# A change to a kernel

A Trainium2 kernel in Tile for eight cores. Each change is traced through the code before it is run; then its result is given, and at the end why.

## The inputs

From the reference program:

~~~python
D_MODEL = 1024
BATCH = 1
SEQ = 512
DEPTH = 4
N_MIXERS = 3
GRID_W = 64
D_FF = -(-8 * D_MODEL // (3 * 256)) * 256
NORM_EPS = 1e-6
NEG_INF = -1e30
QBLK = 128
A_GROUPS = ((128, 1), (512, 4), (2048, 16))
A_NG = len(A_GROUPS)
A_HEAD_DIM = 64
A_HEADS = D_MODEL // A_HEAD_DIM
A_QKV = 3 * A_NG * A_HEADS * A_HEAD_DIM
B_HEAD_DIM = 128
B_HEADS = D_MODEL // B_HEAD_DIM
B_KV_HEADS = 2
B_ROPE_THETA = 10000.0
B_QKV = (B_HEADS + 2 * B_KV_HEADS) * B_HEAD_DIM
C_HEADS = 16
C_Q_LORA = 384
C_KV_LORA = 256
C_NOPE = 64
C_ROPE = 32
C_V = 64
C_ROPE_THETA = 10000.0
C_IN = C_Q_LORA + C_KV_LORA + C_ROPE
N_A = (DEPTH + 2) // 3
N_B = (DEPTH + 1) // 3
N_C = DEPTH // 3
kernel_name = 'hybrid_dilated_axial_mla_encoder'
_drawn_inputs = setup_float32
def setup_float32(seed: int = 0) -> dict:
    key = jax.random.key(0)
    ks = jax.random.split(key, 20)
    f32 = jnp.float32
    def w(k, shape, fan_in):
        return jax.random.normal(k, shape, f32) * (fan_in ** -0.5)
    def g(k, shape):
        return 1.0 + 0.05 * jax.random.normal(k, shape, f32)
    return {
        'x': jax.random.normal(ks[0], (BATCH, SEQ, D_MODEL), f32),
        'norm_mix_pre': g(ks[1], (DEPTH, D_MODEL)),
        'norm_mix_post': g(ks[2], (DEPTH, D_MODEL)),
        'norm_ffn_pre': g(ks[3], (DEPTH, D_MODEL)),
        'norm_ffn_post': g(ks[4], (DEPTH, D_MODEL)),
        'ffn_wg': w(ks[5], (DEPTH, D_MODEL, D_FF), D_MODEL),
        'ffn_wu': w(ks[6], (DEPTH, D_MODEL, D_FF), D_MODEL),
        'ffn_wd': w(ks[7], (DEPTH, D_FF, D_MODEL), D_FF),
        'a_wqkv': w(ks[8], (N_A, D_MODEL, A_QKV), D_MODEL),
        'a_wo': w(ks[9], (N_A, A_HEADS * A_HEAD_DIM, D_MODEL), A_HEADS * A_HEAD_DIM),
        'b_wqkv': w(ks[10], (N_B, D_MODEL, B_QKV), D_MODEL),
        'b_qnorm': g(ks[11], (N_B, B_HEAD_DIM)),
        'b_knorm': g(ks[12], (N_B, B_HEAD_DIM)),
        'b_wo': w(ks[13], (N_B, B_HEADS * B_HEAD_DIM, D_MODEL), B_HEADS * B_HEAD_DIM),
        'c_win': w(ks[14], (N_C, D_MODEL, C_IN), D_MODEL),
        'c_qnorm': g(ks[15], (N_C, C_Q_LORA)),
        'c_kvnorm': g(ks[16], (N_C, C_KV_LORA)),
        'c_wuq': w(ks[17], (N_C, C_Q_LORA, C_HEADS * (C_NOPE + C_ROPE)), C_Q_LORA),
        'c_wukv': w(ks[18], (N_C, C_KV_LORA, C_HEADS * (C_NOPE + C_V)), C_KV_LORA),
        'c_wo': w(ks[19], (N_C, C_HEADS * C_V, D_MODEL), C_HEADS * C_V),
    }
def setup_float32(seed=0):
    import zlib
    import numpy as np
    out = dict(_drawn_inputs(seed))
    spreads = {}
    factors = {'b_knorm': 2.848, 'c_qnorm': 8.0}
    for name, (base, spread) in spreads.items():
        noise = np.random.default_rng([zlib.crc32(name.encode()), seed]).standard_normal(out[name].shape)
        drawn = base * np.exp(spread * noise) if base else spread * noise
        out[name] = __import__('jax').numpy.asarray(drawn.astype(out[name].dtype))
    for name, factor in factors.items():
        out[name] = (out[name] * factor).astype(out[name].dtype)
    return out
def setup_inputs():
    return {k: jnp.asarray(v).astype(jnp.bfloat16) for k, v in setup_float32(0).items()}
~~~

## The kernel

This version passes the check below.

~~~python
import numpy as np
import ml_dtypes
import concourse.bass as bass
from concourse import mybir
BF = mybir.dt.bfloat16
H = mybir.dt.float16
F32 = mybir.dt.float32
I32 = mybir.dt.int32
ACT = mybir.ActivationFunctionType
ALU = mybir.AluOpType
AX = mybir.AxisListType
GROUPS = [list(range(8))]
EPS = 1e-6
DEPTH = 4
FF = 352
def input_shard_spec():
    ax = ("core_a", "core_b", "hbm")
    return {
        "x": (None, ax, None),
        "ffn_wg": (None, None, ax),
        "ffn_wu": (None, None, ax),
        "ffn_wd": (None, ax, None),
        "c_wuq": (None, None, ax),
        "c_wukv": (None, None, ax),
    }
def _bf(a):
    return np.ascontiguousarray(np.asarray(a, dtype=np.float32)).astype(ml_dtypes.bfloat16)
def _hf(a):
    return np.ascontiguousarray(np.asarray(a, dtype=np.float32)).astype(np.float16)
def _pos_tokens():
    p = np.arange(512)
    s, rr, R, i = p // 256, (p // 128) % 2, (p // 16) % 8, p % 16
    return 64 * R + 4 * i + 2 * s + rr
NEG = -60000.0
def _tables():
    pos = _pos_tokens()
    j = np.arange(128)
    dist = np.zeros((128, 2304), np.float32)
    ok = np.zeros((128, 2304), bool)
    for r in range(4):
        d = np.abs((r + 4 * j)[:, None] - pos[None, :])
        dist[:, r * 512:(r + 1) * 512] = d
        ok[:, r * 512:(r + 1) * 512] = d <= 64
    dj = np.abs(j[:, None] - j[None, :])
    dist[:, 2048:2176] = 4 * dj
    ok[:, 2048:2176] = dj <= 64
    dist[:, 2176:2304] = 4 * dj
    ok[:, 2176:2304] = dj % 4 == 0
    dist = np.where(ok, dist, 1e9)
    sl = (2.0 ** (-8.0 * np.arange(1, 49) / 48)).astype(np.float32).reshape(3, 16)
    slopes = np.zeros((8, 128, 6), np.float32)
    for c in range(8):
        for h in range(2):
            for g in range(3):
                slopes[c, :, h * 3 + g] = -sl[g, 2 * c + h]
    fr = 10000.0 ** (-np.arange(32) * 2.0 / 64)
    bc = np.zeros((512, 128), np.float32)
    bs = np.zeros((512, 128), np.float32)
    for a, pp in enumerate((pos // 64, pos % 64)):
        ang = pp[:, None] * fr[None, :]
        for pr in range(2):
            sli = slice(a * 64 + pr * 32, a * 64 + pr * 32 + 32)
            bc[:, sli] = np.cos(ang)
            bs[:, sli] = np.sin(ang) * (-1 if pr == 0 else 1)
    bc = bc.reshape(4, 128, 128).transpose(1, 0, 2)
    bs = bs.reshape(4, 128, 128).transpose(1, 0, 2)
    fc = 10000.0 ** (-np.arange(16) * 2.0 / 32)
    ang = pos[None, :] * np.concatenate([fc, fc])[:, None]
    sg = np.where(np.arange(32) < 16, -1.0, 1.0)[:, None]
    cq = np.concatenate([np.cos(ang), np.cos(ang), np.sin(ang) * sg, np.sin(ang) * sg], 0)
    ck = np.zeros((8, 64, 64), np.float32)
    for c in range(8):
        l = np.arange(64)
        p = (l // 32) * 256 + ((l // 16) % 2) * 128 + c * 16 + l % 16
        a = pos[p][None, :] * np.concatenate([fc, fc])[:, None]
        ck[c, 0:32] = np.cos(a)
        ck[c, 32:64] = np.sin(a) * sg
    return dict(dist=_bf(dist), slopes=slopes, bc=_hf(bc), bs=_hf(bs), cq=_hf(cq), ck=ck,
                ident=_bf(np.eye(128)), identh=_hf(np.eye(128)))
def kernel(tc, ins, outs):
    nc = tc.nc
    T = _tables()
    dr = {k: nc.inline_tensor(v, name="tab_" + k) for k, v in T.items()}
    pid = nc.sync.partition_id()
    with (
        tc.sbuf_pool(name="const", bufs=1) as cp,
        tc.sbuf_pool(name="wts", bufs=1) as wp,
        tc.sbuf_pool(name="work", bufs=2) as kp,
        tc.psum_pool(name="ps", bufs=2) as pp,
        tc.manual_schedule(engines={mybir.EngineType.PE, mybir.EngineType.Activation,
                                    mybir.EngineType.DVE, mybir.EngineType.SP}),
    ):
        V, S, PE = nc.vector, nc.scalar, nc.tensor
        def bank(name, shape=(128, 512), dt=F32, tag="t"):
            return pp.tile(list(shape), dt, name=name, tag=tag, bufs=2 if tag == "t" else 1)
        def bank2(name, shape=(128, 1024)):
            return pp.tile(list(shape), F32, name=name, tag="s", bufs=2)
        anchor = [None]
        def mm(*a, **k):
            anchor[0] = PE.matmul(*a, **k)
        queue, done, credit = [], set(), [0.0]
        clock, hold, events, tasks = [0.0], [0.0], {}, []
        def post(key, lat):
            events[key] = clock[0] + lat
        def spawn(gen, prio, lat=0.0):
            tasks.append([prio, clock[0] + lat, gen, None, False])
            tasks.sort(key=lambda x: x[0])
        def keep_warm(us):
            n = int(us * 0.95 / 0.135)
            if n > 0:
                ps = bank("warm", (128, 256))
                for _ in range(n):
                    PE.matmul(ps[:], ones[:], warm[:], start=True, stop=True)
        slack = [1.0, 0.0]
        def drive():
            while tasks:
                best, soon = None, None
                blocked = any(x[0] == 100 and x[4] for x in tasks)
                for x in tasks:
                    if x[3] is not None:
                        if x[3] not in events:
                            continue
                        x[1], x[3] = max(x[1], events[x[3]]), None
                    if x[1] <= clock[0]:
                        best = x
                        break
                    soon = x[1] if soon is None else min(soon, x[1])
                if best is None:
                    if blocked:
                        keep_warm(soon - clock[0])
                    clock[0] = soon
                    continue
                best[4] = False
                try:
                    y = next(best[2])
                except StopIteration:
                    tasks.remove(best)
                    continue
                if isinstance(y, str):
                    best[3], best[4] = y, True
                else:
                    clock[0] += y[0]
                    lat = y[1]
                    if best[0] < 100 and lat > 0 and not blocked:
                        lat = lat * slack[0] + slack[1]
                    best[1] = clock[0] + lat
                    if best[0] == 100:
                        feed(sum(y))
        def run(entry):
            for d in entry[2]():
                if anchor[0] is not None:
                    tc.add_manual_dep(
                        d.ins, anchor[0].ins.name,
                        mybir.DependencyInfo(mybir.DependencyClass.Sync, mybir.DependencyReason.DATA),
                        reason="pace the loads")
        def feed(us):
            credit[0] = min(credit[0] + us * 0.9, 1.5)
            if clock[0] < hold[0]:
                return
            while queue and credit[0] > 0 and (queue[0][1] is None or queue[0][1] in done):
                e = queue.pop(0)
                credit[0] -= e[3]
                run(e)
        def need(key):
            while any(e[0] == key for e in queue):
                run(queue.pop(0))
        def later(key, after, cost, fn):
            queue.append((key, after, fn, cost))
        W, made = {}, {}
        def wtile(key, shape, tag, bufs=1, dt=BF):
            if key not in W:
                W[key] = wp.tile(list(shape), dt, name=key, tag=tag, bufs=bufs)
            return W[key]
        def q_aqkv(l, after=None):
            src = ins["a_wqkv"][l].rearrange("(f p) (c n) -> p f c n", p=128, n=1024)
            for k in (0, 3, 1, 4, 2, 5, 6, 7, 8):
                def fn(k=k):
                    t = wtile(f"aw{l}", [128, 9, 8, 128], "aw")
                    return [nc.sync.dma_start(out=t[:, k], in_=src[:, :, k, bass.ds(pid * 128, 128)])]
                later(f"aqkv{l}", after, 1.5, fn)
        def q_wo(l, src, after=None):
            v = src.rearrange("(f p) n -> p f n", p=128)
            for k in range(8):
                def fn(k=k):
                    t = wtile(f"wo{l}", [128, 8, 1024], "wo", 2)
                    return [nc.sync.dma_start(out=t[:, k, :], in_=v[:, k, :])]
                later(f"wo{l}", after, 0.8, fn)
        def q_ffn(l, after=None):
            for k in ("wg", "wu"):
                v = ins["ffn_" + k][l].rearrange("(f p) n -> p f n", p=128)
                for hf in range(2):
                    def fn(k=k, hf=hf, v=v):
                        t = wtile(f"{k}{l}", [128, 8, FF], k, 2)
                        return [nc.sync.dma_start(out=t[:, 4 * hf:4 * hf + 4, :], in_=v[:, 4 * hf:4 * hf + 4, :])]
                    later(f"ffn{l}", after, 1.1, fn)
            for m in range(3):
                def fn(m=m):
                    M = 128 if m < 2 else 96
                    t = wtile(f"wd{l}", [128, 3, 1024], "wd", 2)
                    return [nc.sync.dma_start(out=t[0:M, m, :], in_=ins["ffn_wd"][l, m * 128:m * 128 + M])]
                later(f"ffn{l}", after, 0.8, fn)
        def q_const(key, shape, dt, srcs, cost=0.4, after=None):
            def fn():
                t = W[key] = cp.tile(list(shape), dt, name=key)
                return [nc.sync.dma_start(out=o(t), in_=i) for o, i in srcs]
            later(key, after, cost, fn)
        def full(t):
            return t[:]
        xin = kp.tile([64, 1024], BF, name="xin", tag="dsnd")
        nc.sync.dma_start(out=xin[:], in_=ins["x"][0])
        ident = cp.tile([128, 128], BF, name="ident")
        nc.scalar.dma_start(out=ident[:], in_=dr["ident"][:, :])
        S.preload_act_table_set("natural_log_exp_and_others")
        grows = cp.tile([128, 128], BF, name="grows")
        for gi, k in enumerate(("norm_mix_pre", "norm_mix_post", "norm_ffn_pre", "norm_ffn_post")):
            nc.sync.dma_start(out=grows[gi * 32:(gi + 1) * 32, :],
                              in_=ins[k][:, :].rearrange("l (f p) -> (l f) p", p=128))
        ones = cp.tile([128, 128], BF, name="ones")
        V.memset(ones[:], 1.0)
        warm = cp.tile([128, 256], BF, name="warm")
        V.memset(warm[:], 1.0)
        epst = cp.tile([128, 1], F32, name="epst")
        V.memset(epst[:], EPS)
        onet = cp.tile([128, 1], F32, name="onet")
        V.memset(onet[:], 1.0)
        csnd = [cp.tile([128, 2, 16, 6], H, name=f"csnd{s}") for s in range(2)]
        for s in range(2):
            V.memset(csnd[s][:], 0.0)
        q_aqkv(0)
        for _ in range(2):
            run(queue.pop(0))
        def load_dist():
            W["dist"] = kp.tile([128, 2304], BF, name="dist", tag="rc", bufs=1)
            return [nc.sync.dma_start(out=W["dist"][:], in_=dr["dist"][:, :])]
        later("dist", None, 1.8, load_dist)
        q_const("slopes", [128, 6], F32, [(full, dr["slopes"][bass.ds(pid, 1)].rearrange("a p c -> (a p) c"))])
        q_const("identh", [128, 128], H, [(full, dr["identh"][:, :])])
        q_wo(0, ins["a_wo"][0])
        q_ffn(0)
        bsrc = ins["b_wqkv"][0].rearrange("(f p) n -> p f n", p=128)
        kvo = nc.sync.snap((pid // 4) * 128)
        for c, off in enumerate((pid * 128, kvo + 1024, kvo + 1280)):
            def fn(c=c, off=off):
                t = wtile("bcw", [128, 8, 1088], "aw")
                return [nc.sync.dma_start(out=t[:, :, 704 + c * 128:704 + (c + 1) * 128], in_=bsrc[:, :, bass.ds(off, 128)])]
            later("wb", "a0", 1.5, fn)
        q_const("bct", [128, 4, 128], H, [(full, dr["bc"][:, :, :])])
        q_const("bst", [128, 4, 128], H, [(full, dr["bs"][:, :, :])])
        q_const("bgain", [128, 2, 128], BF, [
            (lambda t: t[:, 0, :], ins["b_qnorm"][0].partition_broadcast(128)),
            (lambda t: t[:, 1, :], ins["b_knorm"][0].partition_broadcast(128))])
        q_wo(1, ins["b_wo"][0])
        q_ffn(1)
        wsrc = ins["c_win"][0].rearrange("(f p) n -> p f n", p=128)
        for k in range(4):
            def fn(k=k):
                t = W["bcw"]
                return [nc.sync.dma_start(out=t[:, 2 * k:2 * k + 2, 0:672], in_=wsrc[:, 2 * k:2 * k + 2, :])]
            later("win", None, 1.1, fn)
        q_const("crows", [5, 128], BF, [
            (lambda t: t[0:3, :], ins["c_qnorm"][0].rearrange("(f p) -> f p", p=128)),
            (lambda t: t[3:5, :], ins["c_kvnorm"][0].rearrange("(f p) -> f p", p=128))])
        q_const("ckt", [64, 64], F32, [(full, dr["ck"][bass.ds(pid, 1)].rearrange("a p c -> (a p) c"))])
        q_const("wuq", [128, 3, 192], BF, [(full, ins["c_wuq"][0].rearrange("(f p) n -> p f n", p=128))], 0.6)
        q_const("wukv", [128, 2, 256], BF, [(full, ins["c_wukv"][0].rearrange("(f p) n -> p f n", p=128))], 0.5)
        q_const("cqt", [128, 512], H, [(full, dr["cq"][:, :])])
        q_wo(2, ins["c_wo"][0], "wo0")
        q_ffn(2, "ffn0")
        q_aqkv(1, "c")
        q_wo(3, ins["a_wo"][1], "wo1")
        q_ffn(3, "ffn1")
        h_res = cp.tile([128, 2, 8, 32], F32, name="h_res")
        def coll(out, in_, stream=None, **kw):
            with tc.collective(replica_groups=GROUPS, shared_outs=[out], sems=1, stream=stream) as cc:
                inc = cc.remote_dma_broadcast_einops(out, in_, remote_sem=cc.sems[0], **kw)
                cc.wait_inc(cc.sems[0], inc, acquire=[out])
        def rsqrt(out, ms, n):
            S.activation(out, ms, ACT.Ln, bias=epst[0:out.shape[0], :], scale=1.0 / n)
            S.activation(out, out, ACT.Exp, scale=-0.5)
        def gain(a, l):
            return gains[:, a, l, :].unsqueeze(2).to_broadcast([128, 8, 32])
        def square(src, name):
            sq = kp.tile([128, 8, 32], BF, name=name + "sq", tag="sq")
            S.activation(sq[:], src, ACT.Square)
            return sq
        def mean_r(sq, ms, name, beside=None):
            for f in range(8):
                mm(ms, ones[:], sq[:, f, :], start=(f == 0), stop=(f == 7))
            r = kp.tile([128, 32], F32, name=name + "r", tag="nr")
            S.activation(r[:], ms, ACT.Ln, bias=epst[:], scale=1.0 / 1024)
            if beside:
                beside()
            S.activation(r[:], r[:], ACT.Exp, scale=-0.5)
            yield 0.25, 0.4
            return r[:].unsqueeze(1).to_broadcast([128, 8, 32])
        def post_norm(ps, s, a, l, ms, name, out=None):
            sq = square(ps, name)
            yg = kp.tile([128, 8, 32], F32, name=name + "yg", tag="yg")
            yield 0.0, 0.45
            hold[0] = max(hold[0], clock[0] + 5.0)
            r = yield from mean_r(sq, ms, name, lambda: V.tensor_tensor(yg[:], ps, gain(a, l), ALU.mult))
            V.tensor_tensor(yg[:], yg[:], r, ALU.mult)
            V.tensor_tensor(h_res[:, s] if out is None else out, yg[:], h_res[:, s], ALU.add)
            yield 0.0, 0.7
        def pre_norm(s, a, l, out, ms, name):
            sq = square(h_res[:, s], name)
            hg = kp.tile([128, 8, 32], F32, name=name + "hg", tag="hg")
            V.tensor_tensor(hg[:], h_res[:, s], gain(a, l), ALU.mult)
            hold[0] = max(hold[0], clock[0] + 3.0)
            yield 0.0, 0.45
            r = yield from mean_r(sq, ms, name)
            return V.tensor_tensor(out, hg[:], r, ALU.mult)
        def send_y(s, a, l, yt, ms, name, key):
            snd = kp.tile([128, 2, 128], H, name=name + "snd", tag="snd")
            sent = yield from pre_norm(s, a, l, snd[:].rearrange("p a (i f) -> p f (a i)", f=8), ms, name)
            if key[0:2] == "y0":
                anchor[0] = sent
            coll(yt[:, 2 * s:2 * s + 2].rearrange("p a r i f -> p a r (i f)"), snd[:],
                 repeat="R p a c -> S p a R c", stream=f"s{s}")
            post(key, 2.9)
            hold[0] = max(hold[0], clock[0] + 1.5)
        def new_yt(name):
            return kp.tile([128, 4, 8, 16, 8], H, name=name, tag="yt")
        def setcols(yt, s, f):
            return yt[:, 2 * s:2 * s + 2, :, :, f].rearrange("p a r i -> p (a r i)")
        def clscols(yt, r, f):
            return yt[:, r, :, :, f].rearrange("p r i -> p (r i)")
        hps = bank("hps")
        for f in range(8):
            mm(hps[:, f * 64:(f + 1) * 64], xin[:, f * 128:(f + 1) * 128],
               ident[0:64, 0:64].rearrange("p (i r) -> p r i", r=4), start=True, stop=True)
        hv = hps[:].rearrange("p (f s i) -> p s f i", f=8, s=2)
        for s in range(2):
            V.tensor_copy(h_res[:, s], hv[:, s])
        gps = bank("gps", (128, 128), BF)
        PE.transpose(gps[:], grows[:], ident[:])
        gains = cp.tile([128, 4, 4, 8], F32, name="gains")
        V.tensor_copy(gains[:], gps[:].rearrange("p (a l f) -> p a l f", a=4, l=4))
        yt = new_yt("yt0")
        for s in range(2):
            spawn(send_y(s, 0, 0, yt, bank(f"m0s{s}", tag="oc"[s])[:, 0:32], f"m0s{s}", f"y0{s}"), s)
        keep_warm(1.0)
        drive()
        keep_warm(1.6)
        def prep_bias():
            need("identh")
            bias = cp.tile([128, 2, 4, 768], H, name="bias")
            dist, slopes = W["dist"], W["slopes"]
            for h in range(2):
                c = h * 3
                V.tensor_scalar(bias[:, h, :, 0:512], dist[:, 0:2048].rearrange("p (r k) -> p r k", r=4),
                                slopes[:, c:c + 1], NEG, op0=ALU.mult, op1=ALU.max)
                for g in (1, 2):
                    V.tensor_scalar(bias[:, h, :, 384 + g * 128:512 + g * 128],
                                    dist[:, 1920 + g * 128:2048 + g * 128].unsqueeze(1).to_broadcast([128, 4, 128]),
                                    slopes[:, c + g:c + g + 1], NEG, op0=ALU.mult, op1=ALU.max)
            return bias
        def expo(src, Wd, scale, mx, nm):
            P = kp.tile([128, Wd], H, name="P" + nm, tag="P", bufs=3)
            sm = kp.tile([128, 2], F32, name="sm" + nm, tag="sm", bufs=4)
            S.activation(P[:], src, ACT.Exp, bias=mx, scale=scale, accum_out=sm[:, 0:1])
            return P, sm
        def soft_plain(sps, Wd, nm):
            mx = kp.tile([128, 1], F32, name="mx" + nm, tag="mx", bufs=4)
            V.tensor_reduce(mx[:], sps[:, 0:Wd], AX.X, ALU.max, negate=True)
            return expo(sps[:, 0:Wd], Wd, 1.0, mx[:], nm)
        def attention(l, nsub, score, soft, pv, nb, us):
            osnd = kp.tile([128, 2, 8, 32], H, name=f"osnd{l}", tag="osnd")
            orcv = kp.tile([128, 2, 8, 32], H, name=f"orcv{l}", tag="orcv")
            y2 = new_yt(f"y2{l}")
            made["y2"] = y2
            units = [(r, h) for r in range(4) for h in range(nsub)]
            n = len(units)
            P, sc, tps, PT, ops = {}, {}, {}, {}, {}
            def scores(k):
                r, h = units[k]
                sc[k] = bank2(f"s{l}{r}{h}")
                score(sc[k], r, h)
            ops[0] = bank(f"o{l}0", (128, 512), tag="o")
            def spin(s, n):
                for _ in range(n):
                    PE.matmul(ops[s][:, 256:512], ones[:], warm[:], start=True, stop=True)
            scores(0)
            spin(0, 6)
            yield 0.3 * us, 0.0
            slack[:] = [1.0, 0.3]
            for k in range(n + 3):
                if k + 1 < n:
                    scores(k + 1)
                if (k - 1) % (n // 2) == 0 and k > 1:
                    hold[0] = max(hold[0], clock[0] + 2.2 * us + 1.5)
                if k < n:
                    r, h = units[k]
                    P[k] = soft(sc.pop(k), r, h, f"{l}{r}{h}")
                    spin(1 if k - 4 >= n // 2 else 0, (5, 3)[k] if k < 2 else 1)
                    yield 0.25 * us, 0.0
                if 0 <= k - 3 < n:
                    r, h = units[k - 3]
                    s, rr = r // 2, r % 2
                    if s and rr == 0 and h == 0:
                        ops[s] = bank(f"o{l}{s}", (128, 512), tag="o")
                    pv(ops[s][:, 0:256].rearrange("p (a q) -> p a q", a=2), rr, r, h, PT.pop(k - 3))
                    if rr == 1 and h == nsub - 1:
                        S.copy(osnd[:, s].rearrange("p R (a i) -> p a R i", a=2),
                               ops[s][:, 0:256].rearrange("p (a R i) -> p a R i", a=2, R=8))
                        coll(orcv[:, s], osnd[:, s], rearrange="R p S i -> S p R i", stream=f"s{s}")
                        hold[0] = max(hold[0], clock[0] + 1.5)
                        spawn(chain_o(l, s, orcv, y2), 2 * l, 2.4)
                    yield 0.25 * us, 0.0
                if 0 <= k - 2 < n:
                    PT[k - 2] = kp.tile([128, nb, 128], H, name=f"PT{l}{k}", tag="PT", bufs=3)
                    dst, src = PT[k - 2][:].rearrange("p b q -> p (b q)"), tps.pop(k - 2)
                    if k % 3 == 0 or k >= n:
                        V.tensor_copy(dst, src[:])
                    else:
                        S.copy(dst, src[:])
                if 0 <= k - 1 < n:
                    p, sm = P.pop(k - 1)
                    V.reciprocal(sm[:, 1:2], sm[:, 0:1])
                    V.tensor_scalar(p[:], p[:], sm[:, 1:2], None, op0=ALU.mult)
                    tp = tps[k - 1] = bank(f"tp{l}{k}", (128, nb * 128), H)
                    for b in range(nb):
                        anchor[0] = PE.transpose(tp[:, b * 128:(b + 1) * 128], p[:, b * 128:(b + 1) * 128],
                                                 W["identh"][:])
                    yield 0.25 * us, 0.25 * us
        def chain_o(l, s, orcv, y2):
            yield f"c{4 * l + s - 1}"
            need(f"wo{l}")
            wo = W[f"wo{l}"]
            ps = bank(f"y{l}{s}", tag="c")
            yps = ps[:, 0:256].rearrange("p (f i) -> p f i", f=8)
            for f in range(8):
                for R in range(8):
                    mm(yps[:, f, :], wo[:, R, f * 128:(f + 1) * 128], orcv[:, s, R, :], start=(R == 0), stop=(R == 7))
                if f % 2:
                    yield 0.45, 0.0
            if s:
                done.add(f"wo{l}")
            yield from post_norm(yps, s, 1, l, ps[:, 256:288], f"pm{l}{s}")
            yield from send_y(s, 2, l, y2, ps[:, 288:320], f"f{l}{s}", f"f{l}{s}")
            post(f"c{4 * l + s}", 0.0)
        def chain_f(l, s, rc, yt):
            n = 4 * l + 2 + s
            yield f"c{n - 1}"
            ps = bank(f"rs{l}{s}", tag="c")
            for R in range(8):
                mm(ps[:, 0:256], W["identh"][:], rc[:, s, R, :], start=(R == 0), stop=(R == 7))
            fps = ps[:, 0:256].rearrange("p (f i) -> p f i", f=8)
            yield 1.1, 0.0
            if l == 3:
                yield from finish_out(s, fps, ps)
                return
            yield from post_norm(fps, s, 3, l, ps[:, 256:288], f"pf{l}{s}")
            if l == 1:
                yown = kp.tile([128, 8, 32], H, name="yown", tag="yown")
                yield from pre_norm(s, 0, 2, yown[:], ps[:, 288:320], f"m2s{s}")
                post(f"c{n}", 0.0)
                yield 0.0, 0.5
                yield from latents(s, yown, yt)
                return
            else:
                yield from send_y(s, 0, l + 1, yt, ps[:, 288:320], f"m{l + 1}s{s}", f"y{l + 1}{s}")
            post(f"c{n}", 0.0)
        def finish_out(s, fps, ps):
            hb = kp.tile([128, 8, 32], BF, name="hb", tag="yown")
            yield from post_norm(fps, s, 3, 3, ps[:, 256:288], f"pf3{s}", out=hb[:])
            if s:
                post("end", 0.0)
            osb = kp.tile([32, 1024], BF, name="osb", tag="dsnd")
            for hf, tag in enumerate("oc"):
                ops = bank(f"out{s}{hf}", (32, 512), BF, tag=tag)
                for f in range(4):
                    PE.transpose(ops[:, f * 128:(f + 1) * 128], hb[:, hf * 4 + f, :], ident[:])
                if hf:
                    V.tensor_copy(osb[:, 512:1024], ops[:])
                else:
                    S.copy(osb[:, 0:512], ops[:])
            oall = wp.tile([32, 8, 1024], BF, name=f"oall{s}", tag="wo", bufs=2)
            coll(oall[:], osb[:], repeat="R p f -> S p R f", stream=f"s{s}")
            dst = outs[0][0].rearrange("(R i s r) f -> s r i R f", R=8, i=16, s=2, r=2)
            for rr in range(2):
                (nc.scalar if s and rr else nc.sync).dma_start(out=dst[s, rr], in_=oall[rr * 16:(rr + 1) * 16])
            post(f"c{14 + s}", 0.0)
            yield 0.3, 0.0
        def mixer_a(l, yt):
            need(f"aqkv{l // 3}")
            li = l // 3
            qT = [kp.tile([128, 512], H, name=f"qT{g}", tag=f"qT{g}", bufs=1) for g in range(3)]
            kT = [kp.tile([128, 512], H, name=f"kT{g}", tag=f"kT{g}", bufs=1) for g in range(3)]
            va = kp.tile([128, 4, 384], H, name="va", tag="va", bufs=1)
            aw = W[f"aw{li}"]
            def qk(s, g):
                ps = bank2("qkps")
                for c in range(2):
                    for f in range(8):
                        mm(ps[:, c * 512:c * 512 + 256], aw[:, c * 3 + g, f, :], setcols(yt, s, f),
                           start=(f == 0), stop=(f == 7))
                        if f in (3, 7):
                            yield 0.53, 0.0
                S.mul(qT[g][:, s * 256:(s + 1) * 256], ps[:, 0:256], 0.125)
                V.tensor_copy(kT[g][:, s * 256:(s + 1) * 256], ps[:, 512:768])
            def vals(r, eng):
                ps = bank("vps", (128, 384))
                for f in range(8):
                    if f == 4:
                        yield 0.8, 0.0
                    mm(ps[:].rearrange("p (g n) -> p g n", g=3), clscols(yt, r, f), aw[:, 6:9, f, :],
                       start=(f == 0), stop=(f == 7))
                if eng:
                    S.copy(va[:, r, :], ps[:])
                else:
                    V.tensor_copy(va[:, r, :], ps[:])
                yield 0.8, 0.0
            if l == 0:
                for g in range(3):
                    for s in range(2):
                        yield f"y{l}{s}"
                        yield from qk(s, g)
                for r in range(4):
                    yield from vals(r, r > 0)
                    if r == 1:
                        made["bias"] = prep_bias()
            else:
                for s in range(2):
                    yield f"y{l}{s}"
                    for g in range(3):
                        yield from qk(s, g)
                    for rr in range(2):
                        yield from vals(2 * s + rr, rr)
            done.add(f"a{li}")
            bias = made["bias"]
            def score(sps, r, h):
                hs = slice(h * 64, h * 64 + 64)
                rs_ = slice(r * 128, (r + 1) * 128)
                mm(sps[:, 0:512], qT[0][hs, rs_], kT[0][hs, :], start=True, stop=True)
                for g in (1, 2):
                    mm(sps[:, 384 + g * 128:512 + g * 128], qT[g][hs, rs_], kT[g][hs, rs_], start=True, stop=True)
            def soft(sps, r, h, nm):
                mx = kp.tile([128, 1], F32, name="mx" + nm, tag="mx", bufs=4)
                sx = kp.tile([128, 768], F32, name="sx" + nm, tag="sx", bufs=2)
                V.tensor_tensor_reduce(sx[:], sps[:, 0:768], bias[:, h, r], -1.0, 3.0e38, ALU.add, ALU.min, mx[:])
                return expo(sx[:], 768, -1.0, mx[:], nm)
            def pv(ops, rr, r, h, PT):
                o = ops[h * 64:h * 64 + 64, rr, :]
                for b in range(6):
                    g, kb = (0, b) if b < 4 else (b - 3, r)
                    mm(o, va[:, kb, g * 128 + h * 64:g * 128 + h * 64 + 64], PT[:, b, :], start=(b == 0), stop=(b == 5))
            yield from attention(l, 2, score, soft, pv, 6, 1.45)
        def prep_b():
            need("bgain")
            bct, bst, bgain = W["bct"], W["bst"], W["bgain"]
            Ct = cp.tile([128, 4, 2, 128], H, name="Ct")
            St = cp.tile([128, 4, 2, 128], H, name="St")
            for c in range(2):
                V.tensor_tensor(Ct[:, :, c, :], bct[:], bgain[:, c, :].unsqueeze(1).to_broadcast([128, 4, 128]), ALU.mult)
                for pr in range(2):
                    sv = St[:, :, c, :].rearrange("p t (a r f) -> p t a r f", a=2, r=2)[:, :, :, pr, :]
                    bv = bst[:].rearrange("p t (a r f) -> p t a r f", a=2, r=2)[:, :, :, pr, :]
                    gv = bgain[:, c, :].rearrange("p (a r f) -> p a r f", a=2, r=2)[:, :, 1 - pr, :]
                    for a in range(2):
                        V.tensor_tensor(sv[:, :, a], bv[:, :, a], gv[:, a].unsqueeze(1).to_broadcast([128, 4, 32]), ALU.mult)
            return Ct, St
        def mixer_b(l, yt):
            Ct, St = made["b"]
            need("wb")
            wb = W["bcw"]
            qT = kp.tile([128, 512], H, name="bqT", tag="qT0", bufs=1)
            kT = kp.tile([128, 512], H, name="bkT", tag="kT0", bufs=1)
            v = kp.tile([128, 4, 128], H, name="bv", tag="v0", bufs=1)
            def tile_in(n):
                ps = bank2(f"bq{n}")
                for f in range(8):
                    mm(ps[:, 0:384], clscols(yt, n, f), wb[:, f, 704:1088], start=(f == 0), stop=(f == 7))
                    if f % 4 == 3:
                        yield 0.8, 0.0
                pend.append((n, ps))
            def rotate():
                n, ps = pend.pop(0)
                junk = kp.tile([128, 128], BF, name="junk", tag="junk")
                ss = kp.tile([128, 2], F32, name="bss", tag="bss")
                qr = kp.tile([128, 256], H, name="bqr", tag="bqr")
                for c in range(2):
                    S.activation(junk[:], ps[:, c * 128:(c + 1) * 128], ACT.Square, accum_out=ss[:, c:c + 1])
                rsqrt(ss[:], ss[:], 128)
                t1 = kp.tile([128, 256], F32, name="bt1", tag="bt1")
                t2 = kp.tile([128, 256], F32, name="bt2", tag="bt2")
                V.tensor_tensor(t1[:], ps[:, 0:256], Ct[:, n].rearrange("p c d -> p (c d)"), ALU.mult)
                pv_ = ps[:, 0:256].rearrange("p (a r f) -> p a r f", a=4, r=2)
                sv = St[:, n].rearrange("p c (a r f) -> p (c a) r f", a=2, r=2)
                tv = t2[:].rearrange("p (a r f) -> p a r f", a=4, r=2)
                for pr in range(2):
                    V.tensor_tensor(tv[:, :, pr, :], pv_[:, :, 1 - pr, :], sv[:, :, pr, :], ALU.mult)
                V.tensor_tensor(qr[:], t1[:], t2[:], ALU.add)
                S.copy(v[:, n, :], ps[:, 256:384])
                ready.append((n, ss, qr))
            def finish():
                n, ss, qr = ready.pop(0)
                dg = kp.tile([128, 2, 128], H, name="bdg", tag="bdg")
                tp = bank(f"bt{n}", (128, 2, 128))
                for c in range(2):
                    V.tensor_scalar(dg[:, c, :], W["identh"][:], ss[:, c:c + 1], 128 ** -0.5 if c == 0 else 1.0,
                                    op0=ALU.mult, op1=ALU.mult)
                    mm(tp[:, c, :], qr[:, c * 128:(c + 1) * 128], dg[:, c, :], start=True, stop=True)
                S.copy(qT[:, n * 128:(n + 1) * 128], tp[:, 0, :])
                S.copy(kT[:, n * 128:(n + 1) * 128], tp[:, 1, :])
            pend, ready = [], []
            yield f"y{l}0"
            yield from tile_in(0)
            yield from tile_in(1)
            yield f"c{4 * l - 1}"
            rotate()
            rotate()
            yield 0.0, 3.0
            yield f"y{l}1"
            yield from tile_in(2)
            finish()
            finish()
            rotate()
            yield from tile_in(3)
            finish()
            rotate()
            yield 0.0, 1.2
            finish()
            def score(sps, r, h):
                mm(sps[:, 0:512], qT[:, r * 128:(r + 1) * 128], kT[:], start=True, stop=True)
            def pv(ops, rr, r, h, PT):
                for b in range(4):
                    mm(ops[:, rr, :], v[:, b, :], PT[:, b, :], start=(b == 0), stop=(b == 3))
            yield from attention(l, 1, score, lambda sps, r, h, nm: soft_plain(sps, 512, nm), pv, 4, 1.1)
        def prep_c():
            need("cqt")
            win, wuq, wukv, crows = W["bcw"], W["wuq"], W["wukv"], W["crows"]
            wrope = cp.tile([128, 3, 128], BF, name="wrope")
            wnope = cp.tile([128, 3, 128], BF, name="wnope")
            wkn = cp.tile([128, 2, 128], BF, name="wkn")
            V.tensor_copy(win[:, :, 672:688], win[:, :, 656:672])
            V.tensor_copy(win[:, :, 688:704], win[:, :, 640:656])
            for h in range(2):
                V.tensor_copy(wnope[:, :, h * 64:h * 64 + 64], wuq[:, :, h * 96:h * 96 + 64])
                V.tensor_copy(wkn[:, :, h * 64:h * 64 + 64], wukv[:, :, h * 128:h * 128 + 64])
                V.tensor_copy(wrope[:, :, h * 32:h * 32 + 32], wuq[:, :, h * 96 + 64:h * 96 + 96])
                V.tensor_copy(wrope[:, :, 64 + h * 32:64 + h * 32 + 16], wuq[:, :, h * 96 + 80:h * 96 + 96])
                V.tensor_copy(wrope[:, :, 64 + h * 32 + 16:64 + h * 32 + 32], wuq[:, :, h * 96 + 64:h * 96 + 80])
            cgps = bank("cgps", (128, 5), BF)
            PE.transpose(cgps[:], crows[:], ident[0:5, 0:5])
            cgain = cp.tile([128, 5], F32, name="cgain")
            V.tensor_copy(cgain[:], cgps[:])
            return wrope, wnope, wkn, cgain
        def latents(s, yown, lat):
            win, ckt, cgain = W["bcw"], W["ckt"], made["c"][3]
            ps = bank(f"cl{s}", tag="o")
            lp = ps[:, 0:192].rearrange("p (m i) -> p m i", m=6)
            for m in (5, 0, 1, 2, 3, 4):
                M = 128 if m < 5 else 64
                for f in range(8):
                    mm(lp[0:M, m, :], win[:, f, m * 128:m * 128 + M], yown[:, f, :], start=(f == 0), stop=(f == 7))
                if m % 2:
                    yield 0.45, 0.0
            out = csnd[s][:].rearrange("p a i f -> p f (a i)")
            k1 = kp.tile([32, 2, 32], F32, name="ck1", tag="ck1")
            V.tensor_tensor(k1[:, 0, :], lp[0:32, 5, :], ckt[0:32, s * 32:(s + 1) * 32], ALU.mult)
            V.tensor_tensor(k1[:, 1, :], lp[32:64, 5, :], ckt[32:64, s * 32:(s + 1) * 32], ALU.mult)
            V.tensor_tensor(out[0:32, 5, :], k1[:, 0, :], k1[:, 1, :], ALU.add)
            sq = kp.tile([128, 5, 32], BF, name="csq", tag="csq")
            S.activation(sq[:], lp[:, 0:5, :], ACT.Square)
            hold[0] = max(hold[0], clock[0] + 3.0)
            yield 0.0, 0.5
            r = kp.tile([128, 2, 32], F32, name="cr", tag="cr")
            for k, (a, b) in enumerate(((0, 3), (3, 5))):
                ms = ps[:, 192 + k * 32:224 + k * 32]
                for f in range(a, b):
                    mm(ms, ones[:], sq[:, f, :], start=(f == a), stop=(f == b - 1))
                S.activation(r[:, k, :], ms, ACT.Ln, bias=epst[:], scale=1.0 / (384 if k == 0 else 256))
            S.activation(r[:], r[:], ACT.Exp, scale=-0.5)
            lg = kp.tile([128, 5, 32], F32, name="clg", tag="clg")
            V.tensor_tensor(lg[:], lp[:, 0:5, :], cgain[:].unsqueeze(2).to_broadcast([128, 5, 32]), ALU.mult)
            for k, (a, b) in enumerate(((0, 3), (3, 5))):
                V.tensor_tensor(out[:, a:b, :], lg[:, a:b, :], r[:, k, :].unsqueeze(1).to_broadcast([128, b - a, 32]), ALU.mult)
            coll(lat[:, 2 * s:2 * s + 2].rearrange("p a r i f -> p a r (i f)"),
                 csnd[s][:].rearrange("p a i f -> p a (i f)"),
                 repeat="R p a c -> S p a R c", stream=f"s{s}")
            yield 0.3, 0.0
            post(f"y2{s}", 2.9)
            post(f"l{s}", 0.0)
            hold[0] = max(hold[0], clock[0] + 1.5)
            if s:
                done.add("c")
        def mixer_c(l, lat):
            wrope, wnope, wkn, cgain = made["c"]
            wukv, cqt = W["wukv"], W["cqt"]
            qh = [kp.tile([96, 512], H, name=f"cq{h}", tag=f"qT{h}", bufs=1) for h in range(2)]
            kh = [kp.tile([96, 512], H, name=f"ckk{h}", tag=f"kT{h}", bufs=1) for h in range(2)]
            v = kp.tile([128, 4, 128], H, name="cv", tag="v0", bufs=1)
            sc = 96 ** -0.5
            for s in range(2):
                yield f"y{l}{s}"
                ss = slice(s * 256, (s + 1) * 256)
                def lv(f):
                    return lat[:, 2 * s:2 * s + 2, :, :, f].rearrange("p a r i -> p (a r i)")
                p1 = bank2(f"cp1{s}")
                for f in range(3):
                    mm(p1[:, 0:256], wnope[:, f, :], lv(f), start=(f == 0), stop=(f == 2))
                for f in range(3):
                    mm(p1[:, 512:768], wrope[:, f, :], lv(f), start=(f == 0), stop=(f == 2))
                p2 = bank2(f"cp2{s}")
                for f in range(2):
                    mm(p2[:, 0:256], wkn[:, f, :], lv(3 + f), start=(f == 0), stop=(f == 1))
                for a in range(2):
                    for f in range(2):
                        mm(p2[:, 512 + a * 128:640 + a * 128].rearrange("p (h e) -> p h e", h=2),
                           lat[:, 2 * s + a, :, :, 3 + f].rearrange("p r i -> p (r i)"),
                           wukv[:, f, :].rearrange("p (h e) -> p h e", h=2)[:, :, 64:128],
                           start=(f == 0), stop=(f == 1))
                yield 1.3, 0.0
                yield "l1"
                t1 = kp.tile([64, 2, 256], F32, name="cr1", tag="cr1", bufs=1)
                V.scalar_tensor_tensor(t1[:, 0, :], p1[0:64, 512:768], sc, cqt[0:64, ss], op0=ALU.mult, op1=ALU.mult)
                V.scalar_tensor_tensor(t1[:, 1, :], p1[64:128, 512:768], sc, cqt[64:128, ss], op0=ALU.mult, op1=ALU.mult)
                for h in range(2):
                    S.mul(qh[h][0:64, ss], p1[h * 64:(h + 1) * 64, 0:256], sc)
                    S.copy(kh[h][0:64, ss], p2[h * 64:(h + 1) * 64, 0:256])
                    V.tensor_copy(kh[h][64:96, ss], lat[0:32, 2 * s:2 * s + 2, :, :, 5].rearrange("p a r i -> p (a r i)"))
                    V.tensor_tensor(qh[h][64:96, ss], t1[h * 32:(h + 1) * 32, 0, :], t1[h * 32:(h + 1) * 32, 1, :], ALU.add)
                S.copy(v[:, 2 * s:2 * s + 2, :], p2[:, 512:768].rearrange("p (a e) -> p a e", a=2))
            def score(sps, r, h):
                mm(sps[:, 0:512], qh[h][:, r * 128:(r + 1) * 128], kh[h][:], start=True, stop=True)
            def pv(ops, rr, r, h, PT):
                for b in range(4):
                    mm(ops[h * 64:h * 64 + 64, rr, :], v[:, b, h * 64:h * 64 + 64], PT[:, b, :],
                       start=(b == 0), stop=(b == 3))
            yield from attention(l, 2, score, lambda sps, r, h, nm: soft_plain(sps, 512, nm), pv, 4, 1.2)
        def ffn_set(l, s, y2, rc, yt):
            yield f"f{l}{s}"
            need(f"ffn{l}")
            slack[:] = [0.9, 0.0]
            wg, wu, wd = (W[f"{k}{l}"] for k in ("wg", "wu", "wd"))
            act = kp.tile([128, 3, 256], H, name=f"act{l}{s}", tag="act")
            jobs = []
            def work():
                for job in jobs[:2]:
                    job()
                del jobs[:2]
            for m in range(3):
                M = 128 if m < 2 else 96
                gps, ups = bank(f"fg{l}{s}{m}", (128, 256)), bank2(f"fu{l}{s}{m}")
                g, e = (kp.tile([128, 256], F32, name=n, tag=n) for n in ("fg", "fe"))
                sg = kp.tile([128, 2, 256], H, name="fs", tag="fs")
                for c, (w, ps) in enumerate(((wg, gps), (wu, ups))):
                    for f in range(8):
                        mm(ps[0:M, 0:256].rearrange("p (r a i) -> p r a i", r=8, a=2),
                           w[:, f, m * 128:m * 128 + M],
                           y2[:, 2 * s:2 * s + 2, :, :, f].rearrange("p a r i -> p r a i"),
                           start=(f == 0), stop=(f == 7))
                        if f in (3, 7):
                            yield 0.53, 0.0
                            work()
                    if c == 0:
                        V.tensor_scalar(g[0:M], gps[0:M, :], -80.0, None, op0=ALU.max)
                        jobs += [
                            lambda g=g, e=e, M=M: S.activation(e[0:M], g[0:M], ACT.Exp, scale=-1.0),
                            lambda e=e, M=M: S.activation(e[0:M], e[0:M], ACT.Ln, bias=onet[0:M, :]),
                            lambda e=e, sg=sg, M=M: S.activation(sg[0:M, 0, :], e[0:M], ACT.Exp, scale=-1.0)]
                V.tensor_tensor(sg[0:M, 1, :], g[0:M], ups[0:M, 0:256], ALU.mult)
                def product(m=m, sg=sg, M=M):
                    V.tensor_tensor(act[0:M, m, :], sg[0:M, 0, :], sg[0:M, 1, :], ALU.mult)
                jobs.append(product)
            dsnd = kp.tile([128, 8, 8, 32], H, name=f"dsnd{l}{s}", tag="dsnd")
            outs_ = {}
            def part(f, m):
                M = 128 if m < 2 else 96
                mm(outs_[f], wd[0:M, m, f * 128:(f + 1) * 128], act[0:M, m, :], start=(m == 0), stop=(m == 2))
            def evac(f, n, src, eng):
                o = dsnd[:, :, f:f + n, :].rearrange("p R f i -> p f R i")
                i_ = src.rearrange("p f (R i) -> p f R i", R=8)
                if eng:
                    V.tensor_copy(o, i_)
                else:
                    S.copy(o, i_)
            hold[0] = max(hold[0], clock[0] + 4.0)
            pair = bank2(f"dnA{l}{s}")
            one = [bank(f"dn{l}{s}{f}", (128, 256)) for f in range(2)]
            outs_[0], outs_[1] = pair[:, 0:256], pair[:, 512:768]
            outs_[2], outs_[3] = one[0][:], one[1][:]
            pair2 = bank2(f"dnB{l}{s}")
            outs_[4], outs_[5] = pair2[:, 0:256], pair2[:, 512:768]
            for f in range(6):
                part(f, 0)
                part(f, 1)
                yield 0.27, 0.0
                work()
            for f in range(2):
                part(f, 2)
            evac(0, 2, pair[:].rearrange("p (f n) -> p f n", f=2)[:, :, 0:256], 0)
            yield 0.27, 0.0
            for f in (2, 3):
                part(f, 2)
                evac(f, 1, outs_[f].unsqueeze(1), 1)
            for f in (4, 5):
                part(f, 2)
            yield 0.53, 0.0
            evac(4, 2, pair2[:].rearrange("p (f n) -> p f n", f=2)[:, :, 0:256], 0)
            for f in (6, 7):
                outs_[f] = bank(f"dn{l}{s}{f}", (128, 256))[:]
                for m in range(3):
                    part(f, m)
                evac(f, 1, outs_[f].unsqueeze(1), f == 6)
                if f == 6:
                    yield 0.4, 0.0
            coll(rc[:, s], dsnd[:].rearrange("p S f i -> p S (f i)"), rearrange="R p S f -> S p R f", stream=f"s{s}")
            clock[0] += 0.4
            spawn(chain_f(l, s, rc, yt), 2 * l + 1, 2.7)
            if s:
                slack[:] = [1.0, 0.0]
            yield 0.0, 0.0
        def main():
            yt = made["yt"]
            for l in range(DEPTH):
                yield from (mixer_a if l in (0, 3) else mixer_b if l == 1 else mixer_c)(l, yt)
                y2 = made["y2"]
                rc = kp.tile([128, 2, 8, 256], H, name=f"rc{l}", tag="rc", bufs=1)
                if l == 1:
                    yt = kp.tile([128, 4, 8, 16, 6], H, name="lat", tag="yt")
                elif l < 3:
                    yt = new_yt(f"yt{l + 1}")
                for s in range(2):
                    yield from ffn_set(l, s, y2, rc, yt)
                    if l == 3 and s:
                        yield "end"
                    if l == 0 and s == 0:
                        made["b"] = prep_b()
                    if l == 1 and s == 0:
                        made["c"] = prep_c()
                done.add(f"ffn{l}")
        made["yt"] = yt
        events["c-1"] = 0.0
        spawn(main(), 100)
        drive()
~~~

## The check

Each version is built for the chip and then run in the instruction-level simulator with its race detector on. The run must end, and the outputs must be finite and agree with the reference within bounds. A version can fail by a data race, a semaphore race, a deadlock, NaN or inf, wrong values, a read of memory that it has not written, or a refusal by the build. The simulator fills memory that was never written with NaN and refuses most reads of bytes that still belong to an earlier tile. Tile gives a tile its slot at its first write; tiles of one tag take their slots in the order in which the code first writes them, while other ready work may be reordered; a deadlock over slots is found when the kernel is built.

## Change 1, to the kernel above

~~~diff
--- before.py
+++ after.py
@@ -566,7 +566,7 @@
             wb = W["bcw"]
             qT = kp.tile([128, 512], H, name="bqT", tag="qT0", bufs=1)
             kT = kp.tile([128, 512], H, name="bkT", tag="kT0", bufs=1)
-            v = kp.tile([128, 4, 128], H, name="bv", tag="v0", bufs=1)
+            qkv = kp.tile([128, 4, 384], H, name="bqkv", tag="va", bufs=1)
             def tile_in(n):
                 ps = bank2(f"bq{n}")
                 for f in range(8):
@@ -577,21 +577,22 @@
             def rotate():
                 n, ps = pend.pop(0)
                 junk = kp.tile([128, 128], BF, name="junk", tag="junk")
-                ss = kp.tile([128, 2], F32, name="bss", tag="bss")
-                qr = kp.tile([128, 256], H, name="bqr", tag="bqr")
+                ss = kp.tile([128, 2], F32, name="bss", tag="bss", bufs=4)
+                qr = kp.tile([128, 256], H, name="bqr", tag="bqr", bufs=4)
+                qk = qkv[:, n, 0:256]
+                S.copy(qkv[:, n, :], ps[:, 0:384])
                 for c in range(2):
-                    S.activation(junk[:], ps[:, c * 128:(c + 1) * 128], ACT.Square, accum_out=ss[:, c:c + 1])
+                    S.activation(junk[:], qkv[:, n, c * 128:(c + 1) * 128], ACT.Square, accum_out=ss[:, c:c + 1])
                 rsqrt(ss[:], ss[:], 128)
-                t1 = kp.tile([128, 256], F32, name="bt1", tag="bt1")
-                t2 = kp.tile([128, 256], F32, name="bt2", tag="bt2")
-                V.tensor_tensor(t1[:], ps[:, 0:256], Ct[:, n].rearrange("p c d -> p (c d)"), ALU.mult)
-                pv_ = ps[:, 0:256].rearrange("p (a r f) -> p a r f", a=4, r=2)
+                t1 = kp.tile([128, 256], H, name="bt1", tag="bt1")
+                t2 = kp.tile([128, 256], H, name="bt2", tag="bt2")
+                V.tensor_tensor(t1[:], qk, Ct[:, n].rearrange("p c d -> p (c d)"), ALU.mult)
+                pv_ = qk.rearrange("p (a r f) -> p a r f", a=4, r=2)
                 sv = St[:, n].rearrange("p c (a r f) -> p (c a) r f", a=2, r=2)
                 tv = t2[:].rearrange("p (a r f) -> p a r f", a=4, r=2)
                 for pr in range(2):
                     V.tensor_tensor(tv[:, :, pr, :], pv_[:, :, 1 - pr, :], sv[:, :, pr, :], ALU.mult)
                 V.tensor_tensor(qr[:], t1[:], t2[:], ALU.add)
-                S.copy(v[:, n, :], ps[:, 256:384])
                 ready.append((n, ss, qr))
             def finish():
                 n, ss, qr = ready.pop(0)
@@ -603,6 +604,9 @@
                     mm(tp[:, c, :], qr[:, c * 128:(c + 1) * 128], dg[:, c, :], start=True, stop=True)
                 S.copy(qT[:, n * 128:(n + 1) * 128], tp[:, 0, :])
                 S.copy(kT[:, n * 128:(n + 1) * 128], tp[:, 1, :])
+            def pause(us):
+                keep_warm(us)
+                clock[0] += us
             pend, ready = [], []
             yield f"y{l}0"
             yield from tile_in(0)
@@ -610,22 +614,22 @@
             yield f"c{4 * l - 1}"
             rotate()
             rotate()
-            yield 0.0, 3.0
             yield f"y{l}1"
             yield from tile_in(2)
+            rotate()
             finish()
             finish()
-            rotate()
             yield from tile_in(3)
             finish()
             rotate()
-            yield 0.0, 1.2
+            pause(1.4)
             finish()
+            pause(0.6)
             def score(sps, r, h):
                 mm(sps[:, 0:512], qT[:, r * 128:(r + 1) * 128], kT[:], start=True, stop=True)
             def pv(ops, rr, r, h, PT):
                 for b in range(4):
-                    mm(ops[:, rr, :], v[:, b, :], PT[:, b, :], start=(b == 0), stop=(b == 3))
+                    mm(ops[:, rr, :], qkv[:, b, 256:384], PT[:, b, :], start=(b == 0), stop=(b == 3))
             yield from attention(l, 1, score, lambda sps, r, h, nm: soft_plain(sps, 512, nm), pv, 4, 1.1)
         def prep_c():
             need("cqt")
~~~

### Trace

1. The hunks in diff order.
 - `v` (tag `v0`) becomes `qkv`, [128,4,384] fp16, tag `va`, bufs=1.
 - In `rotate`, `bss` and `bqr` get bufs=4. One `S.copy(qkv[:, n, :], ps[:, 0:384])` comes first. Square, `t1` and `t2` now read `qkv`, `bt1`/`bt2` become fp16, and the old copy of v goes.
 - `pause(us)` is added: `keep_warm` (tag `t` PSUM, PE only) plus a clock step.
 - In the order, `yield 0.0, 3.0` goes, the third `rotate()` moves ahead of two `finish()` calls, and `yield 0.0, 1.2` becomes `pause(1.4)`, with `pause(0.6)` after the last finish.
 - `pv` reads `qkv[:, b, 256:384]`.

2. Slot of `qkv`. Does tag `va` still hold layer 0 values when `rotate` first writes it? The other user is `va = kp.tile([128, 4, 384], H, name="va", tag="va", bufs=1)`, also 4·384·2 = 3072 bytes per partition, so the slot does not grow. Layer 0's `va` is last read by the matmuls of `pv` in `attention(0,...)`. `main` runs that whole generator, then both `ffn_set(0, s)`, before `mixer_b`. The first write of `bqkv` therefore follows every layer 0 reader in program order. In layer 3, `vals` writes a new `va` after `attention(1,...)` has emitted its last `pv`. Each wait points at instructions already emitted, so no slot cycle arises. `mixer_c` keeps tag `v0` with `cv`, its only remaining user.

3. Who writes what is read? For n = 0, `S.copy` fills `qkv[:, 0, 0:384]`. `ps[:, 0:384]` was filled by the eight matmuls of `tile_in(0)` over `wb[:, f, 704:1088]`, 384 columns, f = 0..7 with start and stop. The copy covers q in 0:128, k in 128:256 and v in 256:384. Square on c = 0, 1 reads 0:128 and 128:256, and `qk` reads 0:256, both behind the copy. The same holds for n = 1, 2, 3, and all four rows are written before `attention`, where `pv` reads b = 0..3. The read `256:384` is the old v. No unwritten bytes are read.

4. Operand legality. The copy is PSUM fp32 to SBUF fp16 on ScalarE, inside the first 512 columns of a two-bank tile, so one bank. `t1`'s tensor_tensor has two SBUF inputs, both starting at partition 0, so the different-quadrant hazard in the Trainium skill's VectorE page does not apply. `qk.rearrange("p (a r f) -> p a r f", a=4, r=2)` splits 256 contiguous elements into 4·2·32, matching `sv` and `tv`. The slice is contiguous because 0:256 is the innermost run. PE reads `qkv[:, b, 256:384]` as a [128,128] fp16 stationary operand with a start offset of whole elements. `ss` stays fp32 for `accum_out`; no reduction goes into a narrow output. These close.

5. The `ready` queue. Run by hand:
 - rotate 0, rotate 1: two (ss, qr) pairs live.
 - `tile_in(2)`, rotate 2: three pairs live before any finish is emitted.
 - finish 0, finish 1: one left.
 - `tile_in(3)`, finish 2, rotate 3, pause, finish 3, pause.
 Would the third `bss` or `bqr` wait for a finish that comes later on the same in-order engine? With two buffers it would, because rotate 2 on ScalarE and VectorE would precede the readers of pair 0. The diff gives both tags bufs=4, so three live pairs fit. `bt1`, `bt2` and `junk` are consumed inside one rotate, so two buffers suffice. `bdg` and `tp` are consumed inside one finish. Every `finish` pops the pair that belongs to its n, giving 0, 1, 2, 3: all 512 columns of `qT` and `kT` are written.

6. PSUM tag `s`, two slots. bq0 and bq1 fill both. bq2 takes bq0's slot, whose only reader now is the copy in rotate 0, emitted before `tile_in(2)`. bq3 takes bq1's, read in rotate 1. `pend` pops 0, 1, then 2 right after `tile_in(2)`, then 3. The first `scores(0)` needs bq2's slot, released by rotate 2. No cycle. The old code held the bank for VectorE too; now ScalarE alone reads it, which removes a second reader.

7. PSUM tag `t` with `pause`. `keep_warm(1.4)` gives int(1.4·0.95/0.135) = 9 matmuls; 0.6 gives 4. Each writes [128,256] fp32 = 1 KiB, within a bank. Order on the tag: bt0, bt1, bt2, warm, bt3, warm. Warm takes bt1's slot, whose ScalarE copies are already emitted; bt3 takes bt2's slot, likewise read; the second warm takes the first warm's slot. The warm tiles have no reader, which leaves only PE as accessor. Matmuls start and complete in program order, per the Trainium skill's TensorE page. `ones` and `warm` were set at kernel start. It closes.

8. Does removing two yields let another task interleave wrongly? Before the first rotate stands `yield f"c{4 * l - 1}"`, which is `c3`. `chain_f(0,1)` posts it after its `send_y` has posted `y11`, so layer 0 chains have issued their work by then, and `yield f"y{l}1"` still waits on `y11`. No chain is spawned again until `attention(1)` reaches its half-way send, so nothing else contends for the engines in this span. The collective writes to `yt` are waited by `coll`, untouched.

9. Loads. `feed(sum(y))` loses the credit of the 3.0 and 1.2 yields, so `wo1`, `ffn1`, `win` may be issued later. Could a consumer miss its tile? `chain_o` calls `need("wo1")`, `ffn_set` calls `need("ffn1")`, `prep_c` calls `need("cqt")`, which pops everything in front of it. Entries gated by `"c"` lie behind those keys. So the loads only move; `pace the loads` still ties them to an earlier matmul, since `keep_warm` does not touch `anchor`.

10. Values. Raw q and k are now rounded to fp16 before the norm and rotation, and `t1`, `t2` are fp16 as `qr` already was. The activations are normalised and the weights scaled by fan-in, so q and k have size about 1; with `b_knorm` at 2.848 the products reach perhaps a few tens, far from 65504. Each rounding is about 2^-11 relative, finer than the bf16 gains and weights. The sum of squares of the rounded values matches the values being normalised. v was fp16 already. No visible error is expected beyond the existing one.

11. Space in SBUF: `bt1` and `bt2` shrink by 512 bytes per buffer, 2048 in all; `bqr` grows by 1024 and `bss` by two small buffers. The total falls.

12. Weighing. No step leaves a fault. The riskiest new access is the third rotate's `bss`/`bqr` allocation ahead of the first finish, closed by `bufs=4` on both tags; next is the reuse of `va`, closed by layer 0's `pv` being emitted before `mixer_b` starts. A small doubt remains about the tolerance for the added fp16 rounding. The forecast is that the version passes.

Verdict before the run: it passes the check (chance of passing: 91 in 100).

### Result

The version passed the check.

## Why change 1 passed

A near version deadlocked:

~~~text
concourse.bass_interp.DeadlockException: Deadlock detected!
Tile bss_1402 (needed by I-1405, InstActivation from kernel.py::585) is waiting for a slot of tag 'bss' (without tag= or offset=, a tile's tag is its name) of pool 'work' (bufs=2); all of that tag's slots are held by bss_1343, bss_1357.
Tile bqr_1403 (needed by I-1414, InstTensorTensor from kernel.py::595) is waiting for a slot of tag 'bqr' (without tag= or offset=, a tile's tag is its name) of pool 'work' (bufs=2); all of that tag's slots are held by bqr_1344, bqr_1358.
If the tiles on a line above must be live at the same time, raise bufs= for their tag or give some of them another tag.
[cut]
~~~

From that version to this one:

~~~diff
--- before.py
+++ after.py
@@ -578,6 +578,6 @@
                 n, ps = pend.pop(0)
                 junk = kp.tile([128, 128], BF, name="junk", tag="junk")
-                ss = kp.tile([128, 2], F32, name="bss", tag="bss")
-                qr = kp.tile([128, 256], H, name="bqr", tag="bqr")
+                ss = kp.tile([128, 2], F32, name="bss", tag="bss", bufs=4)
+                qr = kp.tile([128, 256], H, name="bqr", tag="bqr", bufs=4)
                 qk = qkv[:, n, 0:256]
                 S.copy(qkv[:, n, :], ps[:, 0:384])
~~~

The place most easily broken is the third `rotate()`, which now stands between `tile_in(2)` and the first `finish()`. Each `rotate()` leaves an `ss` and a `qr` in `ready` for `finish()` to read, so three pairs are live at once: n = 0, 1 and 2. `bufs=4` on `bss` and `bqr` gives each its slot.

The near version differs only in those two lines, and pool `work` gives two slots by default. Its message says tile `bss_1402`, needed by an InstActivation, and `bqr_1403`, needed by an InstTensorTensor, wait while all slots are held by `bss_1343`, `bss_1357` and `bqr_1344`, `bqr_1358`. Those holders are likely the pairs of rotates 0 and 1.

The slots would be freed by `finish()`. Its `V.tensor_scalar` reads `ss`, but in the code's order it stands behind rotate 2's `V.tensor_tensor(qr[:], t1[:], t2[:], ALU.add)`, which needs the third `bqr` slot. The `mm` that reads the old `qr` needs the `dg` which that `V.tensor_scalar` writes. `tc.manual_schedule` lists DVE, so it has to issue these two in the written order: hence a cycle.

The rule, that tiles live together need that many slots, comes from the message and the code. Tile found the cycle while building, so no program reaches a chip.

The trace in hindsight. The forecast was right. Step 5 decided it: it counted three live pairs, saw that two buffers would stall rotate 2 ahead of pair 0's readers, and closed the point with `bufs=4`. The near version's message confirms that stall on both tags. Recounted: 9 and 4 warm matmuls in step 7, and 2048 bytes saved against 1024 added for `bqr` in step 11. Step 10's "perhaps a few tens" was an estimate; the pass settles its doubt about tolerance, for these inputs only. The pass also agrees with the `va` slot reuse in step 2 and the PSUM order in steps 6 and 7, as far as the simulator checks them.

To carry over. When a change moves a producer call ahead of the calls that consume earlier outputs, count the tiles of each tag that are live at once and compare with `bufs`, including a default taken from the pool.
